# A change to a kernel

A Trainium2 kernel in raw Bass. Each change is traced through the code before it is run; then its result is given, and at the end why.

## The inputs

From the reference program:

~~~python
D_MODEL = 1024
BATCH = 1
SEQ = 128
DEPTH = 2
DEC_BATCH = 1
DEC_SEQ = 256
PAST_LEN = 128
GRID_W = 64
N_EVEN = (DEPTH + 1) // 2
N_ODD = DEPTH // 2
NORM_EPS = 1e-6
ROPE_BASE = 10000.0
HA = 4
DKA = 128
DVA = 128
GLA_CHUNK = 16
HB = 4
DKB = 128
DVB = 128
MLSTM_CHUNK = 64
HQ_C = 8
HKV_C = 2
G_C = HQ_C // HKV_C
HD_C = 64
WINDOW = 128
BAND_BLOCK = 128
H_D = 8
D_CQ = 384
D_C = 256
NOPE = 64
ROPE = 32
VD = 64
Q_BLOCK = 128
D_FF = -(-8 * D_MODEL // (3 * 256)) * 256
MIX_EVEN = HA * DVA + HB * DVB
MIX_ODD = HQ_C * HD_C + H_D * VD
EVEN_SPLITS = (HA * DKA, HA * DKA, HA * DKA, HA * DVA, HA * DVA, HB * DKB, HB * DKB, HB * DVB, HB * DVB, 4 * HB)
ODD_SPLITS = (HQ_C * HD_C, HKV_C * HD_C, HKV_C * HD_C, D_CQ, D_C, ROPE)
P_EVEN = sum(EVEN_SPLITS)
P_ODD = sum(ODD_SPLITS)
F32 = jnp.float32
kernel_name = 'hybrid_diffusion_prefix_trunk_step'
~~~

The reference program's inputs, by name, type and shape:

~~~text
x_prompt: float32 [1, 128, 1024]
x_sample: float32 [1, 256, 1024]
state_hgrn: float32 [1, 1, 2, 4, 128, 128]
state_mlstm_c: float32 [1, 1, 2, 4, 128, 128]
state_mlstm_n: float32 [1, 1, 2, 4, 128]
state_mlstm_m: float32 [1, 1, 2, 4]
cache_swa_k: float32 [1, 1, 128, 2, 64]
cache_swa_v: float32 [1, 1, 128, 2, 64]
cache_mla_ckv: float32 [1, 1, 128, 256]
cache_mla_krope: float32 [1, 1, 128, 32]
c: float32 [1, 1024]
c_ctx: float32 [1024]
w_in_even: float32 [1, 1024, 4624]
hgrn_lower_bounds: float32 [2, 2, 512]
hgrn_norm_g: float32 [1, 128]
mlstm_gate_bias: float32 [1, 4, 4]
mlstm_norm_g: float32 [1, 128]
w_out_even: float32 [1, 1024, 1024]
w_in_odd: float32 [1, 1024, 1440]
swa_sink: float32 [1, 8]
mla_q_norm_g: float32 [1, 384]
mla_w_uq: float32 [1, 384, 768]
mla_kv_norm_g: float32 [1, 256]
mla_w_uk: float32 [1, 256, 512]
mla_w_uv: float32 [1, 256, 512]
w_out_odd: float32 [1, 1024, 1024]
ada_w: float32 [2, 1024, 6144]
ada_b: float32 [2, 6144]
norm1_g: float32 [2, 1024]
norm2_g: float32 [2, 1024]
ffn_w1: float32 [2, 1024, 2816]
ffn_w3: float32 [2, 1024, 2816]
ffn_w2: float32 [2, 2816, 1024]
final_norm_g: float32 [1024]
~~~

## The kernel

This version passes the check below. Parts that the changes do not touch are left out, as marked.

~~~python
from contextlib import ExitStack
import numpy as np
import concourse.bass as bass
from concourse import mybir
F32 = mybir.dt.float32
F32R = mybir.dt.float32r
I32 = mybir.dt.int32
ALU = mybir.AluOpType
ACT = mybir.ActivationFunctionType
AX = mybir.AxisListType
P = 128
D = 1024
DT = D // P
# ... lines 14 to 18 left out
FF = 2816
FT = FF // P
# ... lines 21 to 27 left out
ROWS = {}
# ... lines 29 to 43 left out
NCONST = _n
def shape_constants():
# ... lines 46 to 52 left out
    rows, cols = (pos // 64).astype(np.float32), (pos % 64).astype(np.float32)
# ... lines 54 to 58 left out
        for a, at in ((0, rows), (1, cols)):
# ... lines 60 to 79 left out
    rep = np.zeros((P, P), np.float32)
# ... lines 81 to 107 stand in the diff
    units = plan_units()
    RAW, SPLIT = 3, 2
    number = {(n, i): u for u, (n, i, _, _) in enumerate(units)}
    native = [n.startswith("ada") for n, _, _, _ in units]
    split_units = [u for u in range(len(units)) if not native[u]]
    split_index = {u: s for s, u in enumerate(split_units)}
    native_index = {u: s for s, u in enumerate(u for u in range(len(units)) if native[u])}
    ctx = ExitStack()
    with ctx:
        def sb(name, shape, dt=F32):
            return ctx.enter_context(nc.sbuf_tensor(name, shape, dt))
# ... lines 119 to 125 left out
        w_lo = [sb(f"w_lo{i}", [P, 2048], F32R) for i in range(SPLIT)]
        const = sb("const", [P, NCONST])
# ... lines 128 to 134 stand in the diff
        oml = sb("oml", [P, 8])
        lbt = sb("lbt", [P, 3, 8])
# ... lines 137 to 150 left out
        (q, PF, SI, kf, kb, SF, PX, Qd, Kd, Am, S0, C0, va, vb, ga, qm, km) = overlay(
            [(n, HB, F32) for n in ("q", "PF", "SI", "kf", "kb", "SF", "PX", "Qd", "Kd")]
            + [("Am", [P, NCH, H, P], F32), ("S0", [P, 2, H, P], F32), ("C0", [P, 2, H, P], F32), ("va", [P, NCH, 512], F32), ("vb", [P, NCH, 512], F32)]
            + [(n, HB, F32) for n in ("ga", "qm", "km")])
# ... lines 155 to 171 left out
        ob = kb
        S1 = flat(q)[:, 0:1024].rearrange("p (d h v) -> p d h v", d=2, h=H)
        Sout = flat(PX)[:, 0:1024].rearrange("p (d h v) -> p d h v", d=2, h=H)
        o_hg = SF
        hm = PX
# ... lines 177 to 196 left out
        class Ring:
            def __init__(self, name, banks):
                self.name, self.banks, self.n, self.at = name, banks, len(banks), {}
                self.done = sem(name + "_filled")
                self.free = [sem(f"{name}{b}_read") for b in banks]
            def fill(self, pe, key):
                m = self.at[key] = len(self.at)
                if m >= self.n:
                    pe.wait_ge(self.free[m % self.n], m // self.n)
                return bank[self.banks[m % self.n]]
            def filled(self, eng, key):
                eng.wait_ge(self.done, self.at[key] + 1)
                return bank[self.banks[self.at[key] % self.n]]
            def read(self, key):
# ... lines 211 to 217 stand in the diff
        S = {}
# ... lines 219 to 234 left out
        release = {}
# ... lines 236 to 249 left out
        marks = {}
        def mark(mm, key):
            marks[key] = len(marks) + 1
            mm.then_inc(S["half_used"], 1)
        jobs, job_tile = [], []
        for kind, base in (("swa", 0), ("mla", 4)):
# ... lines 256 to 264 left out
                for n in range(len(jobs))]
# ... lines 266 to 271 stand in the diff
        @block.tensor
        def _(pe):
            def raw_unit(u):
                pe.wait_ge(raw_in[u % RAW], raw_need[u])
                return raw[u % RAW][:, 0:2048].rearrange("p (k n) -> p k n", k=DT)
            def weight(u, kt, k, c, n=P):
                at = units[u][3] * k + c
# ... lines 279 to 300 left out
            def tokens(key, u, c, n, chunk, k_tiles=DT, x=(h_hi, h_lo), out=None, more=False, last=True):
# ... lines 302 to 313 left out
                if last:
                    mm.then_inc(dense.done, 1)
                    release[u] = (dense.done, dense.at[key] + 1)
                return bk
            def turn(ring, key, parts):
                bk = ring.fill(pe, key)
                for at, src in parts:
# ... lines 321 to 342 stand in the diff
                    pe.wait_ge(S["stat_read"], n)
                pe.matmul(bank[4][:, 0:T], ones, sq[:, m % 2, :], start=m == 0, stop=m == DT - 1)\
# ... lines 345 to 351 left out
            def ffn(l, ready, n):
                for f in range(FT):
# ... lines 354 to 360 stand in the diff
                        u = number[(f"down{l}", 2 * m + half)]
                        unit_ready(u)
                        for k in range(11):
                            f = 11 * half + k
                            if m == 0:
                                pe.wait_ge(S["u_ready"], FT * l + f + 1)
# ... lines 367 to 383 left out
            pe.matmul(out[:, 0:32], ones[0:1, :], row_in[:, :], start=True, stop=True).then_inc(misc.done, 1)
            pe.wait_ge(S["x_in"], 32)
            for c in range(NCH):
                for g in range(2):
# ... lines 388 to 396 stand in the diff
            def level(i):
                pe.wait_ge(S["level_ready"], i + 1)
                for c in range(NCH):
                    out = misc.fill(pe, ("level", i, c))
                    for h in range(H):
                        mm = pe.matmul(out[:, h * P:(h + 1) * P], Kd[:, h, c * P:(c + 1) * P],
# ... lines 403 to 414 left out
            bk = None
# ... lines 416 to 422 stand in the diff
            for i, c in enumerate((0, 0, 1, 2)):
                misc.was_read(pe, ("kfin", i))
                out = misc.fill(pe, ("kv", i))
                for h in range(H):
                    mm = pe.matmul(out[:, h * P:(h + 1) * P], kt4[i][:, h * P:(h + 1) * P],
# ... lines 428 to 433 stand in the diff
                if c == 1:
# ... lines 435 to 438 left out
                for h in range(H):
# ... lines 440 to 442 left out
                    if c:
                        terms.append(((S0 if c == 1 else S1)[:, 0, h, :], Qd[:, h, t]))
                        terms.append(((S1 if c == 1 else S0)[:, 1, h, :], Kd[:, h, t]))
                    for a, (s, m) in enumerate(terms):
# ... lines 447 to 458 stand in the diff
            for d, tri, order in ((0, tri_f, (0, 1, 2)), (1, tri_b, (0, 2, 1))):
                for i, c in enumerate(order):
                    o = out[:, (c * 2 + d) * 4:(c * 2 + d) * 4 + 4]
                    start = d == 0 and c == 0
                    if i == 2:
# ... lines 464 to 469 stand in the diff
            turn(misc, "k_tok", [(h * P, km[:, h, 0:P]) for h in range(H)])
            for h in range(H):
                bk = dense.fill(pe, ("qk", h))
                blocks = [(0, 0), (1, 1), (1, 2), (2, 2)]
                for i, (s, t) in enumerate(blocks):
                    mm = pe.matmul(bk[:, i * P:(i + 1) * P], km[:, h, s * P:(s + 1) * P], qm[:, h, t * P:(t + 1) * P],
                                   start=i == 0, stop=i == 3, skip_group_check=True)
                mm.then_inc(dense.done, 1)
                bk = dense.fill(pe, ("qk10", h))
                pe.matmul(bk[:, 0:P], km[:, h, 2 * P:3 * P], qm[:, h, P:2 * P], start=True, stop=True)\
                    .then_inc(dense.done, 1)
                for d in range(2):
                    j = 2 * h + d
# ... lines 483 to 488 stand in the diff
                    M = rows[:, d, :]
# ... lines 490 to 508 left out
                    for key, lhs, st in ((("num", j), lambda c: vb[:, c, h * P:(h + 1) * P], C0[:, d, h, :]),
# ... lines 510 to 514 left out
                        if d == 0:
                            pe.matmul(bk[:, P:T], lhs(1), a[:, P:T], start=False, stop=False, skip_group_check=True)
                            mm = pe.matmul(bk[:, 2 * P:T], lhs(2), a[:, T:512], start=False, stop=True,
                                           skip_group_check=True)
                        else:
                            pe.matmul(bk[:, P:2 * P], lhs(1), a[:, P:2 * P], start=False, stop=False,
                                      skip_group_check=True)
                            pe.matmul(bk[:, 2 * P:T], lhs(2), a[:, 2 * P:T], start=False, stop=False,
                                      skip_group_check=True)
# ... lines 524 to 529 stand in the diff
                              skip_group_check=True)
# ... lines 531 to 540 stand in the diff
            features(("kc",), in1(2), 0)
# ... lines 542 to 549 left out
            def norm_of(key, k_tiles, n0):
                out = misc.fill(pe, key)
                for k in range(k_tiles):
                    pe.wait_ge(S["cq_sq"], n0 + k + 1)
                    mm = pe.matmul(out[:, 0:T], ones, sq[:, k % 2, :], start=k == 0, stop=k == k_tiles - 1)
                    if k < k_tiles - 1:
                        mark(mm, (key, k))
# ... lines 557 to 562 stand in the diff
                pe.matmul(out[:, 0:TL], matrix, src, start=True, stop=True).then_inc(misc.done, 1)
# ... lines 564 to 635 left out
            def values(n, job):
                kind, heads, t, k0, nk = job
                misc.was_read(pe, ("pT", n))
                first, last = ends[n]
                if first:
                    pv_bank[0] = pvs.fill(pe, ("pv", job_tile[n]))
                for i, h in enumerate(heads):
                    b = h % 2 * 64
                    at = pv_at(n, h)
                    for k in range(nk // P):
                        chunk = k0 // P + k
                        v = (vt[:, chunk, h // 4 * 64:h // 4 * 64 + 64] if kind == "swa"
                             else vm[:, chunk, h * 64:h * 64 + 64])
                        mm = pe.matmul(pv_bank[0][b:b + 64, at:at + P], v,
                                       pT[:, n % 2, (i * nk + k * P):(i * nk + (k + 1) * P)],
                                       start=k == 0 and (i, at) in starts[n], stop=k == nk // P - 1,
                                       skip_group_check=True)
                if last:
                    mm.then_inc(pvs.done, 1)
                else:
                    mark(mm, ("pv", n))
            pv_bank = [None]
            pe_own = [0]
            for n in range(len(jobs) + 2):
                if n < len(jobs):
                    scores(n, jobs[n])
                if 1 <= n <= len(jobs):
# ... lines 663 to 672 stand in the diff
                turn(misc, ("y", m), [(c * P, ht[:, m % 2, c * P:(c + 1) * P]) for c in range(NCH)])
# ... lines 674 to 722 left out
        def _(act):
# ... lines 724 to 729 left out
            def split_to(end):
                while split_at[0] < min(end, len(split_units)):
                    s = split_at[0]
                    u = split_units[s]
                    n = units[u][2] * units[u][3]
                    act.wait_ge(raw_in[u % RAW], raw_need[u])
                    if s >= SPLIT:
                        act.wait_ge(*release[split_units[s - SPLIT]])
                    act.activation(w_hi[s % SPLIT][:, 0:n], raw[u % RAW][:, 0:n], ACT.Copy)\
                        .then_inc(S["hi_ready"], 1)
                    split_at[0] += 1
# ... lines 741 to 743 left out
            def end_of(name, n):
                return split_index[number[(name, n - 1)]] + 1
            def evacuate(ring, key, dst, src, func=ACT.Copy, **kw):
                bk = ring.filled(act, key)
                act.activation(dst, src(bk), func, **kw).then_inc(ring.read(key), 1)
            def square(src, i, sig="sq_ready"):
                act.activation(sq[:, i % 2, :], src, ACT.Square).then_inc(S[sig], 1)
            def norm(n, base, high=True):
                act.wait_ge(S["stat_done"], 8 * (n + 1))
                act.activation(rstd[:, 0, :], bank[4][:, 0:T], ACT.Ln, bias=eps_col[:, :], scale=1.0 / D)\
                    .then_inc(S["stat_read"], 1)
                act.wait_ge(S["stat_read"], n + 1)
                act.activation(rstd[:, 0, :], rstd[:, 0, :], ACT.Exp, scale=-0.5).then_inc(S["rstd_ready"], 1)
                if high:
                    for m in range(DT):
                        act.wait_ge(S["ht_ready"], base + m + 1)
                        act.activation(h_hi[:, m, :], ht[:, m % 2, :], ACT.Copy).then_inc(S["hhi_ready"], 1)
# ... lines 761 to 770 left out
            def ffn(l, n):
                end = end_of(f"up{l}", FT)
                for f in range(FT):
                    ahead(f"up{l}", f, end)
                    bk = dense.filled(act, ("gate", l, f))
                    if f >= 2:
                        dense.was_read(act, ("up", l, f - 2))
                    act.activation(sa[:, f % 2, :], bk[:, 0:T], ACT.Silu).then_inc(dense.read(("gate", l, f)), 1)
                    dense.was_read(act, ("up", l, f))
                    act.activation(u_hi[:, f, :], uf[:, f % 2, :], ACT.Copy).then_inc(S["uhi_ready"], 1)
                for m in range(DT):
                    split_to(min(split_index[number[(f"down{l}", 2 * m + 1)]] + SPLIT, end_of(f"down{l}", 16)))
                    dense.was_read(act, ("down", l, m))
                    squares(n, m)
            act.dma_start(const[:, 0:256], I["shape_constants"][:, 0:256]).then_inc(S["const_in"], 16)
            for name, (at, k) in ROWS.items():
                a = I[name]
                src = {1: lambda: a.rearrange("(r e) -> r e", e=P),
# ... lines 789 to 791 left out
                act.dma_start(vec_rows[at:at + k, :], src).then_inc(S["rows_in"], 16)
# ... lines 793 to 810 left out
            act.activation(cond[:, :, 1], col("c_ctx"), ACT.Silu).then_inc(S["cond_ready"], 1)
# ... lines 812 to 816 left out
            for m in range(DT):
                squares(0, m)
            norm(0, 0)
            end = end_of("gates", 1)
            split_to(SPLIT)
            for j in range(12):
                ahead("in0", j // 2, end)
                bk = dense.filled(act, ("in0", j))
                h = j % 4
                dst, f = ((q, ACT.Silu), (PF, ACT.Sigmoid), (SI, ACT.Sigmoid))[j // 4]
                act.activation(dst[:, h, :], bk[:, 0:T], f).then_inc(dense.read(("in0", j)), 1)
            for j in range(6, 18):
# ... lines 829 to 835 left out
                else:
                    for i in (2 * j, 2 * j + 1):
                        dst, f, sc = {4: (ga, ACT.Silu, 1.0), 5: (qm, ACT.Copy, P ** -0.5), 6: (km, ACT.Copy, 1.0),
                                      8: (ob, ACT.Sigmoid, 1.0)}[i // 4]
                        evacuate(dense, ("in0", i), dst[:, i % 4, :], lambda b: b[:, 0:T], f, scale=sc)
            act.wait_ge(S["qi_ready"], 2)
            for i in range(4):
                evacuate(misc, ("kfin", i), kt4[i], lambda b: b[:, :])
            for i in range(2):
                bk = misc.filled(act, ("kv", i))
                act.activation(Sout[:, i, :, :], bk[:, :].rearrange("p (h v) -> p h v", h=H), ACT.Copy)\
                    .then_inc(misc.read(("kv", i)), 1)
            misc.was_read(act, ("kv", 1))
            act.dma_start(O[2].rearrange("b n d h k v -> k (b n d) h v"), Sout).then_inc(S["s_out"], 16)
            def mixer_out(kind, src, n0, base):
                for h in range(H + 1):
                    if h < H:
                        if h >= 2:
                            misc.filled(act, (kind, h - 2))
                        square(src[:, h, :], h, "mo_sq")
                    if h:
                        g = h - 1
                        bk = misc.filled(act, (kind, g))
                        if n0 + g >= 2:
                            act.wait_ge(S["mo_t"], n0 + g - 1)
                        act.activation(rstd[:, g % 2, :], bk[:, 0:T], ACT.Ln, bias=eps_col[:, :], scale=1.0 / P)\
                            .then_inc(misc.read((kind, g)), 1)
                        misc.was_read(act, (kind, g))
                        act.activation(rstd[:, g % 2, :], rstd[:, g % 2, :], ACT.Exp, scale=-0.5)\
                            .then_inc(S["mo_rstd"], 1)
                        act.wait_ge(S["ht_ready"], base + g + 1)
                        act.activation(h_hi[:, base - 8 + g, :], ht[:, g % 2, :], ACT.Copy)\
                            .then_inc(S["hhi_ready"], 1)
# ... lines 869 to 881 left out
            for d in range(2):
                act.activation(ss_row[:, d, :], rows[:, d, P:T], ACT.Exp, scale=-1.0, bias=m0_col[:, d:d + 1])\
                    .then_inc(S["rows_done"], 1)
            split_to(split_index[number[("out0", 0)]] + SPLIT)
            for h in range(H):
                if h:
                    act.wait_ge(S["A_ready"], 2 * h)
# ... lines 889 to 923 left out
            for dst, src in cache:
                act.dma_start(dst, src).then_inc(S["cache_in"], 16)
            norm(2, 24)
            end = end_of("uv", 2)
            split_to(split_index[number[("in1", 0)]] + SPLIT)
            for j in range(4):
                ahead("in1", j // 2, end)
                evacuate(dense, ("qc", j), qc[:, j, :], lambda b: b[:, 0:T])
            ahead("in1", 2, end)
# ... lines 933 to 982 left out
            act.activation(out_r[:], bk[:, 3 * P:3 * P + 32], ACT.Copy).then_inc(misc.read(("ctx_cache",)), 1)
            misc.was_read(act, ("ctx_cache",))
            act.dma_start(O[6].rearrange("b n t h e -> (b n t) (h e)"), out_k[:]).then_inc(S["odd_sent"], 16)
            act.dma_start(O[7].rearrange("b n t h e -> (b n t) (h e)"), vt[:, 0, :]).then_inc(S["odd_sent"], 16)
            act.dma_start(O[8].rearrange("b n t e -> (b n t) e"), out_c[:]).then_inc(S["odd_sent"], 16)
            act.dma_start(O[9].rearrange("b n t e -> (b n t) e"), out_r[:]).then_inc(S["odd_sent"], 16)
            for n in range(len(jobs) + 2):
                if n < len(jobs):
                    kind, heads, t, k0, nk = jobs[n]
                    scale = 64 ** -0.5 if kind == "swa" else 96 ** -0.5
# ... lines 993 to 1003 left out
                if 1 <= n <= len(jobs):
                    kind, heads, t, k0, nk = jobs[n - 1]
                    w = len(heads) * nk
                    if n >= 3:
                        if ("pv", n - 3) in marks:
                            act.wait_ge(S["half_used"], marks[("pv", n - 3)])
# ... lines 1010 to 1012 left out
                if n >= 2 and ends[n - 2][1]:
                    tile = job_tile[n - 2]
                    bk = pvs.filled(act, ("pv", tile))
                    act.activation(mix_part(h_hi, tile), mix_bank(bk, tile), ACT.Copy).then_inc(S["pv_hi"], 1)
            split_to(split_index[number[("out1", 0)]] + SPLIT)
            out_projection(1, 3)
            norm(3, 32)
            act.wait_ge(S["odd_sent"], 64)
            ffn(1, 4)
            norm(4, 0, high=False)
# ... lines 1023 to 1031 left out
        def _(dve):
            own = [0]
            col = lambda name, i=None: (vec[:, ROWS[name][0]:ROWS[name][0] + ROWS[name][1]] if i is None
                                        else vec[:, ROWS[name][0] + i:ROWS[name][0] + i + 1])
            def step(ins):
# ... lines 1037 to 1054 stand in the diff
                g = vec[:, ROWS[f"norm{n % 2 + 1}_g"][0] + 8 * l:][:, 0:8]
                step(dve.tensor_tensor(gain[:, n], gain[:, n], g.unsqueeze(2).to_broadcast([P, 8, 2]), ALU.mult))
            def low(m, base):
# ... lines 1058 to 1064 stand in the diff
                for m in range(DT):
                    if m >= 2:
                        dve.wait_ge(S["h_ready"], base + m - 1)
                    step(dve.tensor_tensor(ht[:, m % 2, :], X[:, m, :], rstd[:, 0, :], ALU.mult))
                    for c, a, b in ((1, 0, TC), (0, TC, T)):
                        ins = dve.tensor_scalar(ht[:, m % 2, a:b], ht[:, m % 2, a:b], gain[:, n, m, c:c + 1],
                                                mod[:, l, 8 * k + m, c:c + 1], ALU.mult, ALU.add)
# ... lines 1072 to 1077 stand in the diff
                for c, a, b in ((1, 0, TC), (0, TC, T)):
                    ins = dve.scalar_tensor_tensor(X[:, m, a:b], bk[:, a:b], mod[:, l, 8 * k + m, c:c + 1],
                                                   X[:, m, a:b], ALU.mult, ALU.add)
                ins.then_inc(dense.read(key), 1)
            def ffn(l):
                def low_u(f):
                    dve.wait_ge(S["uhi_ready"], FT * l + f + 1)
                    dve.tensor_tensor(u_lo[:, f, :], uf[:, f % 2, :], u_hi[:, f, :].bitcast(F32), ALU.subtract)\
                        .then_inc(S["u_ready"], 1)
                for f in range(FT):
                    dense.was_read(dve, ("gate", l, f))
                    bk = dense.filled(dve, ("up", l, f))
                    if f >= 2:
                        dve.wait_ge(S["u_ready"], FT * l + f - 1)
                    dve.tensor_tensor(uf[:, f % 2, :], sa[:, f % 2, :], bk[:, 0:T], ALU.mult)\
                        .then_inc(dense.read(("up", l, f)), 1)
# ... lines 1094 to 1100 stand in the diff
            own[0] += 1
            bk = misc.filled(dve, "vec")
            dve.tensor_copy(vec[:, :], bk[:, 0:NROWS]).then_inc(misc.read("vec"), 1)
            bk = misc.filled(dve, "ada_b")
            dve.tensor_copy(ada_b_col[:, :], bk[:, 0:96]).then_inc(misc.read("ada_b"), 1)
# ... lines 1106 to 1119 left out
            step(dve.tensor_tensor(lbt[:, 2, :], lbt[:, 0, :], lbt[:, 1, :], ALU.add))
# ... lines 1121 to 1128 stand in the diff
                    dense.was_read(dve, ("in0", 4 + j))
                    step(dve.tensor_scalar(f[:, h, :], f[:, h, :], oml[:, j:j + 1], lb[:, j:j + 1], ALU.mult, ALU.add))
# ... lines 1131 to 1134 left out
            for i, L in enumerate(LEVELS):
# ... lines 1136 to 1166 left out
                for c in range(NCH):
# ... lines 1168 to 1173 left out
                    else:
                        dve.copy_predicated(Am[:, c], mask.bitcast(I32), b3).then_inc(misc.read(("level", i, c)), 1)
# ... lines 1176 to 1178 left out
                .then_inc(S["kfin_ready"], 1)
# ... lines 1180 to 1186 stand in the diff
                for h in range(H):
                    ins = dve.scalar_tensor_tensor(S1[:, d, h, :], S0[:, d, h, :], tot(h), bk[:, h * P:(h + 1) * P],
# ... lines 1189 to 1194 stand in the diff
                .then_inc(dense.read("gates"), 1)
            dense.was_read(dve, "gates")
            for c in range(NCH):
                bk = dense.filled(dve, ("hg_o", c))
# ... lines 1199 to 1206 stand in the diff
                    dve.scalar_tensor_tensor(ht[:, h % 2, :], src[:, h, :], g, gate[:, h, :], ALU.mult, ALU.mult)\
                        .then_inc(S["ht_ready"], 1)
# ... lines 1209 to 1215 stand in the diff
            dve.wait_ge(S["gates_abs"], 1)
            dve.tensor_tensor(LF, LF, LE, ALU.subtract).then_inc(S["gates_log"], 1)
            bk = misc.filled(dve, "B")
# ... lines 1219 to 1224 stand in the diff
                    .then_inc(misc.read(("rows", c)), 1)
                misc.was_read(dve, ("rows", c))
            sh = 1
            while sh < TL:
                f, g = rows[:, 0, :], rows[:, 1, :]
                step(dve.tensor_copy(row_copy, f))
                for lo, hi in ((0, P), (P, T)):
                    if sh < hi - lo:
# ... lines 1233 to 1238 stand in the diff
            for d in range(2):
# ... lines 1240 to 1245 left out
            for h in range(H):
                for d in range(2):
# ... lines 1248 to 1262 left out
                    dve.tensor_tensor(qs, qm[:, h, P:T], bk[:, 0:TL], ALU.mult).then_inc(misc.read(("ss", j)), 1)
# ... lines 1264 to 1266 left out
                        misc.was_read(dve, "k_tok")
# ... lines 1268 to 1273 stand in the diff
                    step(dve.reciprocal(den, den))
                    bk = misc.filled(dve, ("num", j))
                    dst = hm[:, h, :] if d == 0 else hf
                    dve.tensor_tensor(dst, bk[:, 0:T], den, ALU.mult).then_inc(misc.read(("num", j)), 1)
                    misc.was_read(dve, ("num", j))
                    if d == 0:
                        dve.engine_nop().then_inc(S["h_done"], 1)
# ... lines 1281 to 1297 stand in the diff
                src = cqf[:, k, :] if i == 0 else ckvf[:, k - 3, :]
                g = col("mla_q_norm_g", k) if i == 0 else col("mla_kv_norm_g", k - 3)
                dve.scalar_tensor_tensor(src, src, g, rstd[:, i, :], ALU.mult, ALU.mult).then_inc(S["cq_t"], 1)
# ... lines 1301 to 1329 left out
            for n in range(len(jobs) + 2):
# ... lines 1331 to 1359 left out
                if n >= 2 and ends[n - 2][1]:
                    tile = job_tile[n - 2]
                    dve.wait_ge(S["pv_hi"], list(dict.fromkeys(job_tile)).index(tile) + 1)
# ... lines 1363 to 1373 stand in the diff
            dve.wait_ge(S["rstd_ready"], 5)
            for m in range(DT):
# ... lines 1376 to 1386 left out
def kernel(**inputs):
# ... lines 1388 to 1391 left out
    for name in _INS + ["shape_constants"]:
        a = np.ascontiguousarray(inputs[name] if name in inputs else shape_constants())
        arrays[f"in_{name}"] = a
        I[name] = nc.dram_tensor(f"in_{name}", a.shape, mybir.dt.from_np(a.dtype), kind="ExternalInput").ap()
    for i, shape in enumerate(_OUTS):
        O.append(nc.dram_tensor(f"out_{i}", shape, F32, kind="ExternalOutput").ap())
# ... lines 1398 to 1400 left out
~~~

## The check

Each version is built for the chip and then run in the instruction-level simulator with its race detector on. The run must end, and the outputs must be finite and agree with the reference within bounds. A version can fail by a data race, a semaphore race, a deadlock, NaN or inf, wrong values, a read of memory that it has not written, or a refusal by the build. The simulator fills memory that was never written with NaN and refuses most reads of bytes that still belong to an earlier tile.

## Change 1, to the kernel above

~~~diff
--- before.py
+++ after.py
@@ -81,27 +81,43 @@
     rep[96:] = np.tile(np.eye(32, dtype=np.float32), (1, 4))
     put("rep", rep)
     return out
+ADA_PLACES = {"start": 4, "norm0": 1, "hgrn_end": 2, "states": 2, "hgrn_norm": 2, "gates": 3, "mlstm": 3,
+              "mlstm_norm": 1, "norm1": 1, "norm2": 1, "projections": 1, "attention": 2, "norm3": 1}
+assert sum(ADA_PLACES.values()) == 24
+def ada_pairs(place):
+    at = 0
+    for name, n in ADA_PLACES.items():
+        if name == place:
+            return range(at, at + n)
+        at += n
+    raise KeyError(place)
 def plan_units():
     units = []
     add = lambda name, n, kt, cols: units.extend((name, i, kt, cols) for i in range(n))
+    def ada(place):
+        units.extend((f"ada{p // 12}", 2 * (p % 12) + i, DT, 256) for p in ada_pairs(place) for i in range(2))
+    ada("start")
     for l in range(2):
-        ada = lambda a, b: units.extend((f"ada{l}", i, DT, 256) for i in range(4 * a, 4 * b))
-        ada(0, 2)
         if l == 0:
+            ada("norm0")
             add("in0", 18, DT, 256)
             units.append(("gates", 0, DT, 16))
-            ada(2, 5)
+            for place in ("hgrn_end", "states", "hgrn_norm", "gates", "mlstm", "mlstm_norm"):
+                ada(place)
             add("out0", 4, DT, 256)
+            ada("norm1")
         else:
+            ada("norm2")
             add("in1", 5, DT, 256)
             units.append(("in1", 5, DT, 160))
+            ada("projections")
             add("uq", 2, 3, 384)
             add("uk", 2, 2, 256)
             add("uv", 2, 2, 256)
-            ada(2, 5)
+            ada("attention")
             add("out1", 4, DT, 256)
+            ada("norm3")
         add(f"up{l}", FT, DT, 256)
-        ada(5, 6)
         add(f"down{l}", 16, 11, 128)
     return units
 def build(nc, I, O):
@@ -128,7 +144,7 @@
         vec = sb("vec", [P, NROWS])
         ada_b_col = sb("ada_b_col", [P, 96])
         cond = sb("cond", [P, DT, 2])
-        ada_row = sb("ada_row", [2, 1024])
+        ada_row = sb("ada_row", [2, 2, 512])
         mod = sb("mod", [P, 2, 48, 2])
         gain = sb("gain", [P, 4, DT, 2])
         lb = sb("lb", [P, 8])
@@ -211,7 +227,8 @@
                 return self.free[self.at[key] % self.n]
             def was_read(self, eng, key):
                 eng.wait_ge(self.read(key), self.at[key] // self.n + 1)
-        dense = Ring("dense", [0, 1, 2, 3])
+        dense = Ring("dense", [0, 1, 2])
+        adas = Ring("ada", [3])
         misc = Ring("misc", [5, 6, 7])
         pvs = Ring("pv", [4])
         STAT = bank[4]
@@ -266,6 +283,8 @@
         def pv_at(n, h):
             kind, heads, t, _, _ = jobs[n]
             return (h - heads[0]) // 2 * P if t == 0 else (t - 1) * P
+        at_jobs = [4 * (i + 1) for i in range(len(ada_pairs("attention")))]
+        fill_after = {n: [p] for n, p in zip(at_jobs, ada_pairs("attention"))}
         starts = []
         for n, (kind, heads, t, _, _) in enumerate(jobs):
             starts.append({(i, 0) for i in range(2)} if t == 0 else ({(0, 0)} if t == 1 else set()))
@@ -321,22 +340,26 @@
                     rows, cols = src.shape
                     tr = pe.transpose(bk[0:cols, at:at + rows], src, const[0:rows, 0:rows])
                 tr.then_inc(ring.done, 1)
-            def modulation(l, first, end):
-                for i in range(first, end):
-                    u = number[(f"ada{l}", i)]
-                    w = raw_unit(u)
-                    out = misc.fill(pe, ("ada", l, i))
-                    for k in range(DT):
-                        mm = pe.matmul(out[0:2, 0:256], cond[:, k, :], w[:, k, :], start=k == 0, stop=k == DT - 1)
-                    mm.then_inc(misc.done, 1)
-                    release[u] = (misc.done, misc.at[("ada", l, i)] + 1)
-                    if i % 4 == 3:
-                        g = i // 4
-                        out = misc.fill(pe, ("mod", l, g))
-                        misc.was_read(pe, ("ada", l, i))
+            def modulation(place, pairs=None):
+                for p in (ada_pairs(place) if pairs is None else pairs):
+                    out = adas.fill(pe, ("ada", p))
+                    for i in range(2):
+                        u = number[(f"ada{p // 12}", 2 * (p % 12) + i)]
+                        w = raw_unit(u)
+                        for k in range(DT):
+                            mm = pe.matmul(out[0:2, 256 * i:256 * i + 256], cond[:, k, :], w[:, k, :],
+                                           start=i == 0 and k == 0, stop=k == DT - 1, skip_group_check=True)
+                        if i == 0:
+                            mark(mm, ("ada", p))
+                            release[u] = (S["half_used"], marks[("ada", p)])
+                    mm.then_inc(adas.done, 1)
+                    release[u] = (adas.done, adas.at[("ada", p)] + 1)
+                    if p % 2:
+                        out = adas.fill(pe, ("mod", p // 2))
                         for j in range(8):
-                            tr = pe.transpose(out[:, 2 * j:2 * j + 2], ada_row[:, j * P:(j + 1) * P], const[0:2, 0:2])
-                        tr.then_inc(misc.done, 1)
+                            tr = pe.transpose(out[:, 2 * j:2 * j + 2],
+                                              ada_row[:, j // 4, j % 4 * P:j % 4 * P + P], const[0:2, 0:2])
+                        tr.then_inc(adas.done, 1)
             def stat(n, m):
                 pe.wait_ge(S["sq_ready"], 8 * n + m + 1)
                 if m == 0 and n:
@@ -354,7 +377,6 @@
                     u = number[(f"up{l}", f)]
                     features(("gate", l, f), u, 0, ready=ready if f == 0 else None)
                     features(("up", l, f), u, P)
-                modulation(l, 20, 24)
                 for m in range(DT):
                     out = dense.fill(pe, ("down", l, m))[:, 0:T]
                     for half in range(2):
@@ -388,9 +410,11 @@
                     turn(dense, ("x", c, g), [(j * P, xtok[:, c, (4 * g + j) * P:(4 * g + j + 1) * P])
                                               for j in range(4)])
             pe.wait_ge(S["cond_ready"], 1)
-            modulation(0, 0, 8)
+            modulation("start", range(0, 2))
             for m in range(DT):
                 stat(0, m)
+            modulation("start", range(2, 4))
+            modulation("norm0")
             in0 = lambda c: (number[("in0", c // 256)], c % 256)
             for j in range(12):
                 features(("in0", j), *in0(j * P), ready=0 if j == 0 else None)
@@ -416,7 +440,7 @@
             for c in range(NCH):
                 bk = tokens("gates", number[("gates", 0)], 0, 16, c, out=None if c == 0 else (bk, 16 * c),
                             last=c == NCH - 1)
-            modulation(0, 8, 20)
+            modulation("hgrn_end")
             pe.wait_ge(S["kfin_ready"], 2)
             for i, (src, c) in enumerate(((SF, 0), (PX, 0), (SF, 1), (PX, 2))):
                 turn(misc, ("kfin", i), [(h * P, src[:, h, c * P:(c + 1) * P]) for h in range(H)])
@@ -428,6 +452,7 @@
                                    va[:, c, h * P:(h + 1) * P], start=h == 0, stop=h == H - 1,
                                    skip_group_check=True)
                 mm.then_inc(misc.done, 1)
+            modulation("states")
             for c in range(NCH):
                 misc.was_read(pe, ("level", len(LEVELS) - 1, c))
             for c in range(NCH):
@@ -447,12 +472,15 @@
                         mm = pe.matmul(o, s, m, start=h == 0 and a == 0, stop=h == H - 1 and a == len(terms) - 1,
                                        skip_group_check=True)
                 mm.then_inc(dense.done, 1)
-            def mix_norm(kind, n0):
+            def mix_norm(kind, n0, place):
+                pairs = ada_pairs(place)
                 for h in range(H):
+                    if h % 2 == 0:
+                        modulation(place, pairs[h // 2:h // 2 + 1])
                     pe.wait_ge(S["mo_sq"], n0 + h + 1)
                     out = misc.fill(pe, (kind, h))
                     pe.matmul(out[:, 0:T], ones, sq[:, h % 2, :], start=True, stop=True).then_inc(misc.done, 1)
-            mix_norm("hg_norm", 0)
+            mix_norm("hg_norm", 0, "hgrn_norm")
             tri_f, tri_b = cst("tri_f"), cst("tri_b")
             pe.wait_ge(S["gates_log"], 1)
             out = misc.fill(pe, "B")
@@ -464,6 +492,7 @@
                         pe.matmul(o, ones, LF[:, order[1], d, :], start=False, stop=False, skip_group_check=True)
                     mm = pe.matmul(o, tri, LF[:, c, d, :], start=start, stop=True, skip_group_check=True)
             mm.then_inc(misc.done, 1)
+            modulation("gates", ada_pairs("gates")[0:1])
             misc.was_read(pe, "B")
             for c in range(NCH):
                 turn(misc, ("rows", c), [(k * P, GB[:, c, k, :]) for k in range(4)])
@@ -483,6 +512,7 @@
                     sel = ident[0:4, h:h + 1].to_broadcast([4, P])
                     big = cst("big_f" if d == 0 else "big_b")
                     if j == 0:
+                        modulation("gates", ada_pairs("gates")[1:])
                         pe.wait_ge(S["rows_done"], 2)
                         pe.wait_ge(S["c0_in"], 16)
                     bk = dense.fill(pe, ("M", j))
@@ -524,6 +554,8 @@
                             mm = pe.matmul(bk[:, P:2 * P], lhs(2), a[:, T:512], start=False, stop=True,
                                            skip_group_check=True)
                         mm.then_inc(misc.done if key[0] == "num" else dense.done, 1)
+                    if d:
+                        modulation("mlstm", ada_pairs("mlstm")[h:h + 1])
                     pe.wait_ge(S["k_in_ready"], j + 1)
                     bk = misc.fill(pe, ("C", j))
                     pe.matmul(bk[:, 0:P], k_in[:, j % 2, :], vb[:, 0, h * P:(h + 1) * P], start=True, stop=True,
@@ -531,10 +563,11 @@
                     at = 127 if d == 0 else 0
                     pe.matmul(bk[0:1, P:2 * P], Ew[:, j % 2, at:at + 1], k_tok[:, h * P:(h + 1) * P],
                               start=False, stop=True, skip_group_check=True).then_inc(misc.done, 1)
-            mix_norm("ml_norm", 4)
+            mix_norm("ml_norm", 4, "mlstm_norm")
             out_projection(0, 8, 1)
+            modulation("norm1")
             ffn(0, 16, 2)
-            modulation(1, 0, 8)
+            modulation("norm2")
             in1 = lambda i: number[("in1", i)]
             for j in range(4):
                 features(("qc", j), in1(j // 2), j % 2 * P, ready=24 if j == 0 else None)
@@ -557,6 +590,7 @@
                 mm.then_inc(misc.done, 1)
             norm_of("cq_norm", 3, 0)
             norm_of("ckv_norm", 2, 3)
+            modulation("projections")
             turn_s, turn_m = cst("swa_turn"), cst("mla_turn")
             def rotate(key, matrix, src):
                 out = misc.fill(pe, key)
@@ -663,10 +697,12 @@
                     turned(n - 1, jobs[n - 1])
                 if n >= 2:
                     values(n - 2, jobs[n - 2])
-            modulation(1, 8, 20)
+                if n in fill_after:
+                    modulation("attention", fill_after[n])
             for tile in dict.fromkeys(job_tile):
                 pvs.was_read(pe, ("pv", tile))
             out_projection(1, None, 3)
+            modulation("norm3")
             ffn(1, 32, 4)
             for m in range(DT):
                 pe.wait_ge(S["y_ready"], m + 1)
@@ -1037,18 +1073,17 @@
                 own[0] += 1
                 ins.then_inc(S["dve_own"], 1)
                 dve.wait_ge(S["dve_own"], own[0])
-            def modulation(l, first, end):
-                for i in range(first, end):
-                    bk = misc.filled(dve, ("ada", l, i))
-                    dve.tensor_copy(ada_row[:, i % 4 * 256:i % 4 * 256 + 256], bk[0:2, 0:256])\
-                        .then_inc(misc.read(("ada", l, i)), 1)
-                    if i % 4 == 3:
-                        g = i // 4
-                        bk = misc.filled(dve, ("mod", l, g))
+            def modulation(place, pairs=None):
+                for p in (ada_pairs(place) if pairs is None else pairs):
+                    bk = adas.filled(dve, ("ada", p))
+                    dve.tensor_copy(ada_row[:, p % 2, :], bk[0:2, :]).then_inc(adas.read(("ada", p)), 1)
+                    if p % 2:
+                        l, g = p // 12, p % 12 // 2
+                        bk = adas.filled(dve, ("mod", p // 2))
                         dve.tensor_tensor(mod[:, l, 8 * g:8 * g + 8, :], bk[:, 0:16].rearrange("p (j c) -> p j c", c=2),
                                           ada_b_col[:, 48 * l + 8 * g:48 * l + 8 * g + 8].unsqueeze(2)
-                                          .to_broadcast([P, 8, 2]), ALU.add).then_inc(misc.read(("mod", l, g)), 1)
-                        misc.was_read(dve, ("mod", l, g))
+                                          .to_broadcast([P, 8, 2]), ALU.add).then_inc(adas.read(("mod", p // 2)), 1)
+                        adas.was_read(dve, ("mod", p // 2))
             def gains(n):
                 l, k = n // 2, 1 + 3 * (n % 2)
                 step(dve.tensor_scalar(gain[:, n], mod[:, l, 8 * k:8 * k + 8, :], 1.0, None, ALU.add))
@@ -1058,7 +1093,7 @@
                 dve.wait_ge(S["hhi_ready"], base + m + 1)
                 dve.tensor_tensor(h_lo[:, m, :], ht[:, m % 2, :], h_hi[:, m, :].bitcast(F32), ALU.subtract)\
                     .then_inc(S["h_ready"], 1)
-            def norm(n, base):
+            def norm(n, base, place):
                 l, k = n // 2, 3 * (n % 2)
                 gains(n)
                 dve.wait_ge(S["rstd_ready"], n + 1)
@@ -1072,6 +1107,7 @@
                     ins.then_inc(S["ht_ready"], 1)
                     if m:
                         low(m - 1, base)
+                    modulation(place, ada_pairs(place)[m:m + 1])
                 low(DT - 1, base)
             def residual(key, l, m, k):
                 bk = dense.filled(dve, key)
@@ -1094,7 +1130,6 @@
                     if f:
                         low_u(f - 1)
                 low_u(FT - 1)
-                modulation(l, 20, 24)
                 for m in range(DT):
                     residual(("down", l, m), l, m, 5)
             dve.memset(eps_col[:, :], EPS).then_inc(S["dve_own"], 1)
@@ -1121,8 +1156,8 @@
             step(dve.reciprocal(lbt[:, 2, :], lbt[:, 2, :]))
             step(dve.tensor_tensor(lb[:, :], lbt[:, 0, :], lbt[:, 2, :], ALU.mult))
             step(dve.tensor_scalar(oml[:, :], lb[:, :], -1.0, 1.0, ALU.mult, ALU.add))
-            modulation(0, 0, 8)
-            norm(0, 0)
+            modulation("start")
+            norm(0, 0, "norm0")
             for d, (f, k) in enumerate(((PF, kf), (SI, kb))):
                 for h in range(H):
                     j = 4 * d + h
@@ -1180,7 +1215,7 @@
             for o, f in ((Qd, PF), (Kd, SI)):
                 dve.tensor_tensor(o[:, :, P:T], q[:, :, P:T], f[:, :, P:T], ALU.mult).then_inc(S["qi_ready"], 1)
             dve.wait_ge(S["qi_ready"], 2)
-            modulation(0, 8, 20)
+            modulation("hgrn_end")
             dve.wait_ge(S["state_in"], 16)
             for d, tot in ((0, lambda h: PF[:, h, 2 * P - 1:2 * P]), (1, lambda h: SI[:, h, 2 * P:2 * P + 1])):
                 bk = misc.filled(dve, ("kv", 2 + d))
@@ -1189,6 +1224,7 @@
                                                    ALU.mult, ALU.add)
                 ins.then_inc(misc.read(("kv", 2 + d)), 1)
             misc.was_read(dve, ("kv", 3))
+            modulation("states")
             bk = dense.filled(dve, "gates")
             dve.tensor_tensor(G, bk[:, 0:48].rearrange("p (c j) -> p c j", c=NCH),
                               rowb[:, 8:24].unsqueeze(1).to_broadcast([P, NCH, 16]), ALU.add)\
@@ -1199,8 +1235,11 @@
                 dve.tensor_copy(o_hg[:, :, c * P:(c + 1) * P], bk[:, :].rearrange("p (h t) -> p h t", h=H))\
                     .then_inc(dense.read(("hg_o", c)), 1)
                 dense.was_read(dve, ("hg_o", c))
-            def mixer_out(src, gate, g, n0, base):
+            def mixer_out(src, gate, g, n0, base, place):
+                pairs = ada_pairs(place)
                 for h in range(H):
+                    if h % 2 == 0:
+                        modulation(place, pairs[h // 2:h // 2 + 1])
                     dve.wait_ge(S["mo_rstd"], n0 + h + 1)
                     dve.tensor_tensor(src[:, h, :], src[:, h, :], rstd[:, h % 2, :], ALU.mult).then_inc(S["mo_t"], 1)
                     dve.wait_ge(S["mo_t"], n0 + h + 1)
@@ -1209,7 +1248,7 @@
                     dve.wait_ge(S["hhi_ready"], base + h + 1)
                     dve.tensor_tensor(h_lo[:, base - 8 + h, :], ht[:, h % 2, :],
                                       h_hi[:, base - 8 + h, :].bitcast(F32), ALU.subtract).then_inc(S["h_ready"], 1)
-            mixer_out(o_hg, ga, col("hgrn_norm_g"), 0, 8)
+            mixer_out(o_hg, ga, col("hgrn_norm_g"), 0, 8, "hgrn_norm")
             G5 = G.rearrange("p c (d k h) -> p c d k h", d=2, k=2)
             dve.engine_nop().then_inc(S["gates_ready"], 1)
             step(dve.tensor_scalar(LF, G5[:, :, :, 1, :], 0.0, None, ALU.min))
@@ -1219,6 +1258,7 @@
             B4 = bk[:, 0:24].rearrange("p (c d h) -> p c d h", c=NCH, d=2)
             dve.tensor_copy(GB[:, :, 2:4, :], B4)
             dve.tensor_tensor(GB[:, :, 0:2, :], G5[:, :, :, 0, :], B4, ALU.subtract).then_inc(misc.read("B"), 1)
+            modulation("gates", ada_pairs("gates")[0:1])
             for c in range(NCH):
                 bk = misc.filled(dve, ("rows", c))
                 dve.tensor_copy(rows[:, :, c * P:(c + 1) * P], bk[0:4, :].rearrange("p (k t) -> p k t", k=4))\
@@ -1233,6 +1273,8 @@
                         dve.tensor_tensor(f[:, lo + sh:hi], f[:, lo + sh:hi], row_copy[:, lo:hi - sh], ALU.max)
                         last = dve.tensor_tensor(g[:, lo:hi - sh], g[:, lo:hi - sh], g[:, lo + sh:hi], ALU.max)
                 step(last)
+                if sh in (8, 64):
+                    modulation("gates", ada_pairs("gates")[1:2] if sh == 8 else ada_pairs("gates")[2:])
                 sh *= 2
             dve.wait_ge(S["small_in"], 64)
             dve.tensor_scalar(rows[:, 0:2, 0:P], rows[:, 0:2, 0:P], 0.0, None, ALU.max)
@@ -1268,6 +1310,8 @@
                     at = 127 if d == 0 else 0
                     dve.tensor_scalar(k_in[:, j % 2, :], k_tok[:, h * P:(h + 1) * P], Ew[:, j % 2, at:at + 1], None,
                                       ALU.mult).then_inc(S["k_in_ready"], 1)
+                    if d:
+                        modulation("mlstm", ada_pairs("mlstm")[h:h + 1])
                     misc.was_read(dve, ("em", j))
                     dense.was_read(dve, ("den", j))
                     step(dve.tensor_tensor(den, den, em, ALU.max))
@@ -1281,17 +1325,17 @@
                     else:
                         dve.tensor_tensor(hm[:, h, :], hm[:, h, :], hf, ALU.add).then_inc(S["h_done"], 1)
             dve.wait_ge(S["h_done"], 8)
-            mixer_out(hm, ob, col("mlstm_norm_g"), 4, 12)
+            mixer_out(hm, ob, col("mlstm_norm_g"), 4, 12, "mlstm_norm")
             for m in range(DT):
                 residual(("out", 0, m), 0, m, 2)
             dense.was_read(dve, ("out", 0, 7))
-            norm(1, 16)
+            norm(1, 16, "norm1")
             dve.wait_ge(S["s_out"], 16)
             dve.wait_ge(S["m_sent"], 16)
             dve.wait_ge(S["c_sent"], 32)
             ffn(0)
-            modulation(1, 0, 8)
-            norm(2, 24)
+            norm(2, 24, "norm2")
+            modulation("projections")
             for k in range(5):
                 i = 0 if k < 3 else 1
                 dve.wait_ge(S["cq_rstd"], i + 1)
@@ -1363,11 +1407,12 @@
                     bk = pvs.filled(dve, ("pv", tile))
                     dve.tensor_tensor(mix_part(h_lo, tile), mix_bank(bk, tile), mix_part(h_hi, tile).bitcast(F32),
                                       ALU.subtract).then_inc(pvs.read(("pv", tile)), 1)
-            modulation(1, 8, 20)
+                if n in fill_after:
+                    modulation("attention", fill_after[n])
             for m in range(DT):
                 residual(("out", 1, m), 1, m, 2)
             dense.was_read(dve, ("out", 1, 7))
-            norm(3, 32)
+            norm(3, 32, "norm3")
             dve.wait_ge(S["odd_sent"], 64)
             ffn(1)
             dense.was_read(dve, ("down", 1, 7))
~~~

### Trace

1. The diff, hunk by hunk:
   - `ADA_PLACES`, `ada_pairs` and `plan_units` reorder the raw weight stream. A pair p is units `2*(p%12)` and `+1` of `ada{p//12}`.
   - `ada_row` goes from [2,1024] to [2,2,512], the same bytes.
   - `dense` drops to banks 0-2. A new ring `adas` holds bank 3.
   - `at_jobs` and `fill_after` give attention jobs 4 and 8 one pair each.
   - PE `modulation` works by pair, with `mark` on `half_used` and with `adas.done`.
   - The PE calls move to start, norm0, hgrn_end, states, both mix_norms, gates, mlstm, norm1, norm2, projections, attention and norm3.
   - DVE `modulation` and its calls move likewise, with a place argument for `norm` and `mixer_out`.
   - No ACT line is changed.

2. Are the pair numbers complete and in time? The counts 4,1,2,2,2,3,3,1,1,1,1,2,1 sum to 24. This gives start 0-3, norm0 4, hgrn_end 5-6, states 7-8, hgrn_norm 9-10, gates 11-13, mlstm 14-16, mlstm_norm 17, norm1 18, norm2 19, projections 20, attention 21-22 and norm3 23. `norm(0)` needs groups 0,1 (pairs 0-3). `residual` with k=2 needs pairs 4,5. `norm(1)` needs 6-9 and down needs 10,11. `norm(2)` needs 12-15, out1 needs 16,17, `norm(3)` needs 18-21 and down1 needs 22,23. Each set is finished before its reader on DVE, so this closes.

3. Bank 3 accumulation. The first matmul of a pair has `start=i == 0 and k == 0`, and the other half's first has start False. The Trainium skill's PSUM page says a first_mm matmul clears the bits of the whole bank on the written quadrants, so columns 256-511 are overwritten by i=1, k=0 and accumulated afterwards. Half 0 is not cleared again. The values are right.

4. The one-bank ring. `fill` m waits `free[0] >= m`. For p=0, m=0 has no wait. For p=1, m=1 waits for the copy of p=0. For mod 0, m=2 waits for the copy of p=1, so the transposes read both halves of `ada_row` after they are written. For p=2, m=3 waits for the mod read. DVE overwrites half 0 only after `adas.filled` of p=2, which follows those transposes on PE. The last fill, mod 11, has m=35 and waits for 35 reads. The order of pairs on DVE equals that on PE. No race is found here.

5. Release of raw slots. Half 0 gets `release[u] = (S["half_used"], marks[...])` and half 1 gets `adas.done`. Both increments sit on the last matmul of their half, and PE matmuls complete in program order. `marks` counts in PE program order, and its other increments are PE's as well. This closes for the values of the semaphores.

6. Does the unit order agree with what consumes the units? The raw ring has `RAW = 3` slots, `raw[u % RAW]`. Unit u can be loaded only after unit u-3 is released. The loader's lines are left out, but the slot arithmetic and `release` are printed. On PE, the call order matches the plan order through mlstm_norm, out0, norm1 and up0. PE alone shows no inversion.

7. ACT also consumes raw units, through `split_to`: `act.wait_ge(raw_in[u % RAW], raw_need[u])`. The question is whether ACT asks for a split unit while native units before it are still held, and PE needs ACT to reach them. At the start, `split_to(SPLIT)` follows `norm(0, 0)`. The units before in0 are start and pair 4, which PE consumes without any input from the split. This one is fine. The limit `end_of("gates", 1)` keeps the in0 phase from running past gates, which is fine too.

8. The next ACT request is printed after the `ss_row` activations and before its mLSTM loop: `split_to(split_index[number[("out0", 0)]] + SPLIT)`, followed by `for h in range(H): if h: act.wait_ge(S["A_ready"], 2 * h)`. With SPLIT = 2 it splits out0 units 0 and 1. Let out0 unit 0 be unit U. The new plan puts mlstm pairs 14, 15, 16 and mlstm_norm pair 17 right before it: U-1 and U-2 are pair 17, U-3 is the second half of pair 16, U-4 its first half.
   - Unit U reuses the slot of U-3, so it needs pair 16's second half released.
   - Unit U+1 reuses the slot of U-2, so it needs pair 17's first half released.

9. When does PE release those? `modulation("mlstm", ada_pairs("mlstm")[h:h + 1])` runs under `if d:`, so pair 14 is at j=1, pair 15 at j=3, pair 16 at j=5. Pair 17 is in `mix_norm("ml_norm", 4, "mlstm_norm")`, after j=7. In the old plan those native units were consumed by `modulation(0, 8, 20)` and later calls outside this loop, so out0 followed units already spent by then.

10. Can PE reach j=5 with ACT stopped before its loop? At j=0 PE meets `pe.wait_ge(S["k_in_ready"], j + 1)`, which DVE raises with `k_in` computed from `Ew[:, j % 2, ...]`. DVE then meets `misc.was_read(dve, ("em", j))`, a wait on another engine's read of the em bank, and uses `em` in `ALU.max`. The ACT loop body is left out, but its `A_ready` wait at 2h and the absence of a printed DVE read of em place that read in ACT's loop. So DVE stops at j=0 at the latest, `h_done` and `k_in_ready` stop at 1 or below, and PE cannot get past j=1. At most pair 14 is consumed; pair 16 is never reached.

11. The circle: ACT waits for raw unit U; the load waits for pair 16's release; PE waits for DVE's `k_in_ready`; DVE waits for a read in ACT's loop; ACT is still in `split_to`. ACT's queue is strict FIFO, so nothing behind the wait runs. Timing cannot free it, since every link is program order or a slot count.

12. Other places. The `ahead` calls up to `end_of("uv", 2)` now cross pair 20, between in1 and uq, which PE consumes only after the ckv norm. The body of `ahead` is left out, so this stays open and comes later anyway. The `out1` split comes after the job loop, when pairs 21 and 22 are spent. In `dense`, three banks instead of four only add waits to the same keys.

13. Weighing: numbering, accumulation, `ada_row` reuse and semaphore counts close. The raw ring with ACT's unmoved out0 prefetch does not, and it binds on every schedule, before any output of the first layer is complete. The forecast is a hang in the mLSTM section, with ACT waiting for the out0 weights.

Verdict before the run: it deadlocks (chance of passing: 4 in 100).

### Result

The version deadlocked.

~~~text
DeadlockException: Deadlock detected!
simulate(): machine quiescent with 17 timeline(s) still parked — deadlock:
  core 0 I-1830: parked on SemWait { wait: SyncWait { sync_type: semaphore, id: 151, ant_name: Some("A_ready"), wait_mode: sem_ge_imm, wait_value: Some(1), wait_reg: None }, receive_overhead_ns: 12 }
  core 0 I-7456: parked on SemWait { wait: SyncWait { sync_type: semaphore, id: 117, ant_name: Some("half_used"), wait_mode: sem_ge_imm, wait_value: Some(15), wait_reg: None }, receive_overhead_ns: 0 }
  core 0 I-7782: parked on SemWait { wait: SyncWait { sync_type: semaphore, id: 115, ant_name: Some("hi_ready"), wait_mode: sem_ge_imm, wait_value: Some(20), wait_reg: None }, receive_overhead_ns: 35 }
[cut]
~~~

## Trying a fix

Step 8 found it. `hi_ready` 20 is out0 unit 0, after 18 in0 units and gates. `half_used` 15 is likely pair 14's first half, still unread: PE likely waits for `A_ready` 1 at j=0. The prefetch must follow ACT's mLSTM loop; `mixer_out` is the printed place.

~~~diff
--- before.py
+++ after.py
@@ -885,4 +885,6 @@
             act.dma_start(O[2].rearrange("b n d h k v -> k (b n d) h v"), Sout).then_inc(S["s_out"], 16)
             def mixer_out(kind, src, n0, base):
+                if kind == "ml_norm":
+                    split_to(split_index[number[("out0", 0)]] + SPLIT)
                 for h in range(H + 1):
                     if h < H:
@@ -919,5 +921,4 @@
                 act.activation(ss_row[:, d, :], rows[:, d, P:T], ACT.Exp, scale=-1.0, bias=m0_col[:, d:d + 1])\
                     .then_inc(S["rows_done"], 1)
-            split_to(split_index[number[("out0", 0)]] + SPLIT)
             for h in range(H):
                 if h:
~~~

At the start of the second `mixer_out`, ACT has left the mLSTM loop, and PE reaches pairs 16 and 17 with no later ACT work, so both out0 loads can arrive. The split counts stay the same. The risks are in left-out lines: the three-bank `dense` ring may hold `qk10` when the next `M` wants its bank, and the engine that makes `w_lo` may wait for out0 before mLSTM work. Passing is somewhat more likely than not. Chance of passing: 62 in 100.

The patched version passed the check.

The run confirms that moving the out0 prefetch behind ACT's mLSTM loop cures the deadlock, and that the feared `dense` and `w_lo` waits do not block; the patched version was not run on a chip. It gives up the overlap of out0's first two splits with that loop. "The prefetch must follow ACT's mLSTM loop" is too wide: it rests on this plan and on where PE takes pairs 16 and 17. With out0's first two units planned between the gates pairs and the mlstm pairs, the old place would need only pairs up to 13 released, and PE takes those before its first `rows_done` wait. That plan was not run, and it rests on left-out lines such as those that make `w_lo`.

## Why change 1 failed

The deciding rule is in the code's own waits: a prefetch may need only raw slots whose release does not depend on work behind that prefetch in its own engine's order. Before the change, `modulation(0, 8, 20)` had consumed every native unit planned between gates and out0.

A chip would hang too (not run). The Trainium skill's TensorE page gives ScalarE a strict FIFO queue.

The trace in hindsight. Steps 8 and 10 decided it, and the root cause is the real one. Step 11's "PE waits for DVE's `k_in_ready`" does not match the message: the printed wait is `A_ready` 1, likely PE's. Step 9's sentence on the old plan mixes two sets of units: `modulation(0, 8, 20)` alone consumed the 12 units of `ada(2, 5)` that stood before out0, while pairs 14 to 17 are units 4 to 11 of ada1, which stood after out0 there and went to `modulation(1, 0, 8)` and `modulation(1, 8, 20)`. Step 10's bound of at most pair 14 holds, though it rested on ACT's left-out loop for the em read. Step 13's "before any output of the first layer is complete" is false: ACT issues the DMA of `Sout` to `O[2]` before it reaches this `split_to`. Step 12's doubt about `ahead` and pair 20 is answered by the patched version, which keeps that pair between in1 and uq and ran to the end.

To carry over. When native and prefetched weights share one in-order raw ring and a plan is reordered, check for each early prefetch that every unit three or more places before it in the plan is released without work that stands behind that prefetch on its own engine.
